# Feed-forward hidden activations transposed by DMA as 16-bit halves instead of on the tensor engine

A Trainium2 kernel in raw Bass, reviewed for correctness before it was run.

## The reference

~~~python
import jax, jax.numpy as jnp
from jax import lax
import numpy as np
D_MODEL = 1024
BATCH = 1
SEQ = 256
DEPTH = 2
HEAD_DIM = 64
A_Q_HEADS = 8
A_KV_HEADS = 2
B_GROUP_CFG = ((128, 1), (512, 4), (2048, 16))
B_HEADS_PER_GROUP = 4
B_GROUPS = len(B_GROUP_CFG)
B_HEADS = B_GROUPS * B_HEADS_PER_GROUP
POOL_WINDOWS = (2, 4, 8, 16)
POOL_GROUPS = len(POOL_WINDOWS)
POOL_GROUP_WIDTH = 128
POOL_WIDTH = POOL_GROUPS * POOL_GROUP_WIDTH
N_BRANCHES = 3
D_FF = ((-(-8 * D_MODEL // 3) + 255) // 256) * 256
GRID_W = 64
ROPE_THETA = 10000.0
BLOCK = 128
EPS = 1e-6
NEG_INF = -1e30
A_Q_WIDTH = A_Q_HEADS * HEAD_DIM
A_KV_WIDTH = A_KV_HEADS * HEAD_DIM
B_WIDTH = B_HEADS * HEAD_DIM
B_OUT_WIDTH = B_HEADS_PER_GROUP * HEAD_DIM
GATE_WIDTH = N_BRANCHES * D_MODEL
IN_WIDTH = A_Q_WIDTH + 2 * A_KV_WIDTH + 3 * B_WIDTH + POOL_WIDTH + GATE_WIDTH
SPLIT_POINTS = (
    A_Q_WIDTH,
    A_Q_WIDTH + A_KV_WIDTH,
    A_Q_WIDTH + 2 * A_KV_WIDTH,
    A_Q_WIDTH + 2 * A_KV_WIDTH + B_WIDTH,
    A_Q_WIDTH + 2 * A_KV_WIDTH + 2 * B_WIDTH,
    A_Q_WIDTH + 2 * A_KV_WIDTH + 3 * B_WIDTH,
    A_Q_WIDTH + 2 * A_KV_WIDTH + 3 * B_WIDTH + POOL_WIDTH,
)
RESID_SCALE = (2 * DEPTH) ** -0.5
kernel_name = 'hybrid_gated_axial_dilated_pool_encoder'
def rms_norm(x, g):
    xf = x.astype(jnp.float32)
    y = xf * lax.rsqrt(jnp.mean(xf * xf, axis=-1, keepdims=True) + EPS)
    return (y * g.astype(jnp.float32)).astype(x.dtype)
def rope_angles(pos, dim):
    inv = ROPE_THETA ** (-jnp.arange(0, dim, 2, dtype=jnp.float32) / dim)
    return pos.astype(jnp.float32)[:, None] * inv[None, :]
def apply_rope(x, ang):
    xf = x.astype(jnp.float32)
    x1, x2 = jnp.split(xf, 2, axis=-1)
    c = jnp.cos(ang)[None, :, None, :]
    s = jnp.sin(ang)[None, :, None, :]
    return jnp.concatenate([x1 * c - x2 * s, x2 * c + x1 * s], axis=-1).astype(x.dtype)
def apply_axial_rope(x, ang_row, ang_col):
    xr, xc = jnp.split(x, 2, axis=-1)
    return jnp.concatenate([apply_rope(xr, ang_row), apply_rope(xc, ang_col)], axis=-1)
def dense_gqa_blocked(q, k, v):
    b, s, hq, dh = q.shape
    hkv = k.shape[2]
    g = hq // hkv
    nb = s // BLOCK
    scale = dh ** -0.5
    qb = q.reshape(b, nb, BLOCK, hkv, g, dh).transpose(1, 0, 2, 3, 4, 5)
    def one_block(q_blk):
        sc = jnp.einsum('bqkgd,bskd->bkgqs', q_blk, k, preferred_element_type=jnp.float32) * scale
        p = jax.nn.softmax(sc, axis=-1)
        return jnp.einsum('bkgqs,bskd->bqkgd', p.astype(v.dtype), v)
    o = lax.map(one_block, qb)
    return o.transpose(1, 0, 2, 3, 4, 5).reshape(b, s, hq * dh)
def dilated_window_attention(q, k, v, dilation, half_span):
    b, s, h, dh = q.shape
    L = s // dilation
    nb = -(-L // BLOCK)
    lp = nb * BLOCK
    bd = b * dilation
    def to_sub(t):
        t = t.reshape(b, L, dilation, h, dh).transpose(0, 2, 1, 3, 4).reshape(bd, L, h, dh)
        return jnp.pad(t, ((0, 0), (0, lp - L), (0, 0), (0, 0)))
    def band(t):
        tp = jnp.pad(t, ((0, 0), (BLOCK, BLOCK), (0, 0), (0, 0)))
        return jnp.concatenate(
            [tp[:, i * BLOCK:i * BLOCK + lp].reshape(bd, nb, BLOCK, h, dh) for i in range(3)], axis=2)
    qb = to_sub(q).reshape(bd, nb, BLOCK, h, dh)
    kb = band(to_sub(k))
    vb = band(to_sub(v))
    sc = jnp.einsum('znqhd,znkhd->znhqk', qb, kb, preferred_element_type=jnp.float32) * (dh ** -0.5)
    blk = jnp.arange(nb)[:, None, None] * BLOCK
    qpos = blk + jnp.arange(BLOCK)[None, :, None]
    kpos = blk - BLOCK + jnp.arange(3 * BLOCK)[None, None, :]
    valid = (jnp.abs(qpos - kpos) <= half_span) & (kpos >= 0) & (kpos < L)
    sc = jnp.where(valid[None, :, None], sc, NEG_INF)
    m = jnp.max(sc, axis=-1, keepdims=True)
    p = jnp.exp(sc - m)
    den = jnp.sum(p, axis=-1, keepdims=True)
    o = jnp.einsum('znhqk,znkhd->znqhd', (p / den).astype(v.dtype), vb)
    lse = (m + jnp.log(den))[..., 0]
    o = o.reshape(b, dilation, lp, h, dh)[:, :, :L].transpose(0, 2, 1, 3, 4).reshape(b, s, h, dh)
    lse = lse.transpose(0, 1, 3, 2).reshape(b, dilation, lp, h)[:, :, :L]
    lse = lse.transpose(0, 2, 1, 3).reshape(b, s, h)
    return o, lse
def multiscale_pool(u, lin, scale):
    b, s, _ = u.shape
    uf = u.astype(jnp.float32).reshape(b, s, POOL_GROUPS, POOL_GROUP_WIDTH)
    cs = jnp.pad(lax.cumsum(uf, axis=1), ((0, 0), (1, 0), (0, 0), (0, 0)))
    t = jnp.arange(s)
    outs = []
    for gi, w in enumerate(POOL_WINDOWS):
        lo = jnp.clip(t - w // 2, 0, s)
        hi = jnp.clip(t + w - w // 2, 0, s)
        mean = (cs[:, hi, gi] - cs[:, lo, gi]) / (hi - lo).astype(jnp.float32)[None, :, None]
        outs.append(mean - uf[:, :, gi])
    pooled = jnp.stack(outs, axis=2).astype(u.dtype)
    mixed = jnp.einsum('bsgc,gcd->bsgd', pooled, lin)
    return mixed.reshape(b, s, POOL_WIDTH) * scale
def setup_inputs(seed: int = 0) -> dict:
    key = jax.random.key(seed)
    ks = jax.random.split(key, 19)
    f32 = jnp.float32
    def nrm(k, shape, fan_in):
        return jax.random.normal(k, shape, f32) * (fan_in ** -0.5)
    def gain(k, shape):
        return 1.0 + 0.02 * jax.random.normal(k, shape, f32)
    return {
        'x': jax.random.normal(ks[0], (BATCH, SEQ, D_MODEL), f32),
        'norm_mix': gain(ks[1], (DEPTH, D_MODEL)),
        'w_in': nrm(ks[2], (DEPTH, D_MODEL, IN_WIDTH), D_MODEL),
        'b_gate': 0.02 * jax.random.normal(ks[3], (DEPTH, GATE_WIDTH), f32),
        'qn_a': gain(ks[4], (DEPTH, HEAD_DIM)),
        'kn_a': gain(ks[5], (DEPTH, HEAD_DIM)),
        'qn_b': gain(ks[6], (DEPTH, HEAD_DIM)),
        'kn_b': gain(ks[7], (DEPTH, HEAD_DIM)),
        'pool_lin': nrm(ks[8], (DEPTH, POOL_GROUPS, POOL_GROUP_WIDTH, POOL_GROUP_WIDTH), POOL_GROUP_WIDTH),
        'pool_scale': gain(ks[9], (DEPTH, POOL_WIDTH)),
        'w_branch_a': nrm(ks[10], (DEPTH, A_Q_WIDTH, D_MODEL), A_Q_WIDTH),
        'w_branch_b': nrm(ks[11], (DEPTH, B_OUT_WIDTH, D_MODEL), B_OUT_WIDTH),
        'w_branch_c': nrm(ks[12], (DEPTH, POOL_WIDTH, D_MODEL), POOL_WIDTH),
        'w_out': nrm(ks[13], (DEPTH, D_MODEL, D_MODEL), D_MODEL) * RESID_SCALE,
        'norm_ffn': gain(ks[14], (DEPTH, D_MODEL)),
        'w_ffn_gate': nrm(ks[15], (DEPTH, D_MODEL, D_FF), D_MODEL),
        'w_ffn_up': nrm(ks[16], (DEPTH, D_MODEL, D_FF), D_MODEL),
        'w_ffn_down': nrm(ks[17], (DEPTH, D_FF, D_MODEL), D_FF) * RESID_SCALE,
    }
def reference(x, norm_mix, w_in, b_gate, qn_a, kn_a, qn_b, kn_b, pool_lin, pool_scale,
              w_branch_a, w_branch_b, w_branch_c, w_out, norm_ffn, w_ffn_gate, w_ffn_up, w_ffn_down):
    b, s, _ = x.shape
    rows = s // GRID_W
    row_idx = jnp.repeat(jnp.arange(rows), GRID_W)
    col_idx = jnp.tile(jnp.arange(GRID_W), rows)
    ang_row = rope_angles(row_idx, HEAD_DIM // 2)
    ang_col = rope_angles(col_idx, HEAD_DIM // 2)
    ang_seq = rope_angles(jnp.arange(s), HEAD_DIM)
    for l in range(DEPTH):
        h = rms_norm(x, norm_mix[l])
        z = h @ w_in[l]
        qa, ka, va, qb, kb, vb, uc, gz = jnp.split(z, SPLIT_POINTS, axis=-1)
        qa = apply_axial_rope(rms_norm(qa.reshape(b, s, A_Q_HEADS, HEAD_DIM), qn_a[l]), ang_row, ang_col)
        ka = apply_axial_rope(rms_norm(ka.reshape(b, s, A_KV_HEADS, HEAD_DIM), kn_a[l]), ang_row, ang_col)
        va = va.reshape(b, s, A_KV_HEADS, HEAD_DIM)
        ya = dense_gqa_blocked(qa, ka, va) @ w_branch_a[l]
        qb = apply_rope(rms_norm(qb.reshape(b, s, B_HEADS, HEAD_DIM), qn_b[l]), ang_seq)
        kb = apply_rope(rms_norm(kb.reshape(b, s, B_HEADS, HEAD_DIM), kn_b[l]), ang_seq)
        qb = qb.reshape(b, s, B_GROUPS, B_HEADS_PER_GROUP, HEAD_DIM)
        kb = kb.reshape(b, s, B_GROUPS, B_HEADS_PER_GROUP, HEAD_DIM)
        vb = vb.reshape(b, s, B_GROUPS, B_HEADS_PER_GROUP, HEAD_DIM)
        o_list, lse_list = [], []
        for gi, (window, dil) in enumerate(B_GROUP_CFG):
            o_g, lse_g = dilated_window_attention(qb[:, :, gi], kb[:, :, gi], vb[:, :, gi], dil, window // (2 * dil))
            o_list.append(o_g)
            lse_list.append(lse_g)
        wts = jax.nn.softmax(jnp.stack(lse_list, axis=0), axis=0)
        ob = jnp.einsum('gbsh,gbshd->bshd', wts.astype(x.dtype), jnp.stack(o_list, axis=0))
        yb = ob.reshape(b, s, B_OUT_WIDTH) @ w_branch_b[l]
        yc = multiscale_pool(uc, pool_lin[l], pool_scale[l]) @ w_branch_c[l]
        gates = jax.nn.sigmoid(gz + b_gate[l]).reshape(b, s, N_BRANCHES, D_MODEL)
        merged = gates[:, :, 0] * ya + gates[:, :, 1] * yb + gates[:, :, 2] * yc
        x = x + merged @ w_out[l]
        h2 = rms_norm(x, norm_ffn[l])
        x = x + (jax.nn.silu(h2 @ w_ffn_gate[l]) * (h2 @ w_ffn_up[l])) @ w_ffn_down[l]
    return x
_drawn_inputs = setup_inputs
def setup_inputs(seed=0):
    import zlib
    import numpy as np
    out = dict(_drawn_inputs(seed))
    spreads = {}
    factors = {'norm_mix': 7.331,
     'b_gate': 8.0,
     'qn_a': 8.0,
     'kn_a': 8.0,
     'qn_b': 8.0,
     'kn_b': 8.0,
     'pool_scale': 8.0,
     'norm_ffn': 4.945}
    for name, (base, spread) in spreads.items():
        noise = np.random.default_rng([zlib.crc32(name.encode()), seed]).standard_normal(out[name].shape)
        drawn = base * np.exp(spread * noise) if base else spread * noise
        out[name] = __import__('jax').numpy.asarray(drawn.astype(out[name].dtype))
    for name, factor in factors.items():
        out[name] = (out[name] * factor).astype(out[name].dtype)
    return out
~~~

## The kernel before

This version passed the check below.

Parts that the change does not touch are left out, as marked.

~~~python
from contextlib import ExitStack
import concourse.bass as bass
from concourse import mybir
F32 = mybir.dt.float32
F32R = mybir.dt.float32r
BF16 = mybir.dt.bfloat16
ALU = mybir.AluOpType
ACT = mybir.ActivationFunctionType
AX_X = mybir.AxisListType.X
P = 128
DEPTH, SEQ, D = 2, 256, 1024
HD = 64
EPS = 1e-6
NEG_INF = -1e30
MT = SEQ // P
KT = D // P
NC = 512
UK = 4
UNIT = UK * NC
D_FF = 2816
A_Q, A_KV, B_W, POOL_W = 512, 128, 768, 512
GROUPS, SLOTS = 3, 4
POOL_G = 4
Z_CHUNKS, GATE_CHUNK, POOL_CHUNK = 13, 7, 6
FC = D_FF // 256
KF = D_FF // P
RING = 4
FIRST_BYTE, SMALL_BYTES = 4224, 11168
U_Z = 0
U_C0, U_C1, U_A0, U_B, U_A1 = 26, 27, 28, 29, 30
U_OUT = 31
U_FFN = 35
U_DOWN = U_FFN + 2 * FC
UNITS = U_DOWN + 11
assert UNITS % RING == 0
QK_A_Q, QK_A_K, QK_B_Q, QK_B_K = 0, 512, 640, 1408
QK_W = 2176
VU_A, VU_B, VU_POOL = 0, 128, 896
VU_W = 1408
Z_PIECES = [
# ... lines 41 to 48 left out
REGIONS = [
# ... lines 50 to 56 left out
HEADS = 34
TURNED = len(REGIONS) * MT
QT_A_Q, QT_A_K, QT_B_Q, QT_B_K, QTILES = 0, 4, 5, 11, 17
PR_MIX, PR_FFN, PR_PS, PR_GAIN, PR_LIN = 0, 8, 16, 20, 20 + 4 * HD
PR_W = PR_LIN + POOL_G * P
ATT = 16
PAIRS = ATT // 2
PAIR_UNIT = 11
TURNS_BEFORE = {
# ... lines 66 to 69 left out
TURNS_WITHIN = {
# ... lines 71 to 76 left out
TURNS_FIRST = (0, U_A1, U_OUT + 3, U_FFN)
def pair_at(t, late):
    p, odd = divmod(t - PAIR_UNIT - late, 2)
    return p if 0 <= p < PAIRS and not odd else None
def turns_before(t):
    out = []
    p = pair_at(t, 1)
    if p is not None:
        out += [("probs", 2 * p), ("probs", 2 * p + 1)]
    out += TURNS_BEFORE.get(t, [])
    i, odd = divmod(t - U_FFN - 3, 2)
    if 0 <= i < FC and not odd:
        out.append(("hidden", i))
    return out
def turns_within(t):
    return TURNS_WITHIN.get(t, [])
QK_BATCH = [(0, 2), (2, 2), (4, 1), (5, 2), (7, 2), (9, 2), (11, 2), (13, 2), (15, 2)]
SCALED = ("mix_x", "mixed", "ffn_x")
SPLIT = ("o", "merged", "hidden")
PLAIN = ("qk", "probs", "pool")
X_BANKS = (4, 0)
def plan_banks():
# ... lines 99 to 108 left out
    for first, name in ((4, "C0"), (0, "C1"), (4, "A0"), (2, "B0"), (0, "B1"), (4, "A1"), (2, "W0"), (0, "W1")):
        pair(first, name)
    for i in range(FC):
        pair(2 * ((i + 1) % 2), f"f{i}")
    pair(X_BANKS[0], "D0")
    pair(X_BANKS[1], "D1")
    n = 0
    for t in range(UNITS):
        for b in turns_before(t) + turns_within(t):
            if b[0] != "o":
                order[6 + n % 2].append(b)
                n += 1
    assert n % 2 == 0
    use = {name: (b, k) for b, names in order.items() for k, name in enumerate(names)}
    return order, use, {b: len(names) for b, names in order.items()}
ORDER, USE, USES = plan_banks()
UNIT_ENDS = {(f"z{c}", 1): 2 * c + 1 for c in range(Z_CHUNKS)}
UNIT_ENDS |= {("C0", 1): U_C0, ("C1", 1): U_C1, ("A0", 1): U_A0, ("B1", 1): U_B, ("A1", 1): U_A1,
              ("W0", 1): U_OUT + 2, ("W1", 1): U_OUT + 3, ("D1", 1): U_DOWN + 10}
UNIT_ENDS |= {(f"f{i}", 1): U_FFN + 2 * i + 1 for i in range(FC)}
FULL = {name: n for b in ORDER for n, name in enumerate([x for x in ORDER[b] if x not in UNIT_ENDS])}
FULLS = {b: len([x for x in names if x not in UNIT_ENDS]) for b, names in ORDER.items()}
HI_TURNS = [b for t in range(UNITS) for b in turns_before(t) + turns_within(t) if b[0] in SCALED + SPLIT]
SCALED_TURNS = [b for b in HI_TURNS if b[0] in SCALED]
EARLY = {b: int(b >= 6) for b in range(8)}
EARLY_TURNS = 2
BEFORE = -1
VECTOR_LINKS = 12 + TURNED * 3 + ATT + 2 * MT + MT * FC
POOL_LINKS = 4 + TURNED
# ... lines 138 to 141 left out
def build(nc, x, stream, params, b_gate, eye, angles, pooling, mask, out):
# ... lines 143 to 145 left out
    with ExitStack() as ctx:
        def sb(name, shape, dt=F32, to=ctx):
            return to.enter_context(nc.sbuf_tensor(name, shape, dt))
        def sem(name):
            return ctx.enter_context(nc.semaphore(name))
# ... lines 151 to 163 left out
        par = sb("par", [P, PR_W])
        sb("align_gap", [P, (8 * UNIT - FIRST_BYTE - SMALL_BYTES) // 4])
        w_hi = sb("w_hi", [P, RING, UK, NC], F32R)
        with ExitStack() as shared:
            w_raw = sb("w_raw", [P, RING, UK, NC], F32, shared)
        w_lo = sb("w_lo", [P, RING, UK, NC], F32R)
        x_sb = sb("x_sb", [P, MT, D])
        aT_hi = sb("aT_hi", [P, KT, SEQ], F32R)
        aT_lo = sb("aT_lo", [P, KT, SEQ], F32R)
        qkT = sb("qkT", [P, QTILES, SEQ])
        probs = sb("probs", [P, 2, NC])
        probsT = sb("probsT", [P, 2, NC])
        scratch = sb("scratch", [P, 3 * NC])
        bias_sb = sb("bias_sb", [P, 2, NC])
        ident = sb("ident", [P, P])
        rope_c = sb("rope_c", [P, 4, MT, HD])
        pool_mat = sb("pool_mat", [P, MT, POOL_G, SEQ])
        mixT_hi = sb("mixT_hi", [P, POOL_G, SEQ], F32R)
        mixT_lo = sb("mixT_lo", [P, POOL_G, SEQ], F32R)
        oT_hi = sb("oT_hi", [P, 6, SEQ], F32R)
        oT_lo = sb("oT_lo", [P, 6, SEQ], F32R)
        with ExitStack() as mixer:
            with ExitStack() as early:
                zqk = sb("zqk", [P, MT, QK_W], F32, early)
            with ExitStack() as late:
                merged = sb("merged", [P, MT, D], F32, late)
                sb("late_gap", [P, QK_W - MT * D], F32, late)
                pooledT = sb("pooledT", [P, POOL_G, SEQ], F32, late)
            sb("late_room", [P, MT * QK_W], F32, mixer)
            zvu = sb("zvu", [P, MT, VU_W], F32, mixer)
            gates = sb("gates", [P, MT, 3 * D], F32, mixer)
        hT_hi = sb("hT_hi", [P, KF, SEQ], F32R)
        hT_lo = sb("hT_lo", [P, KF, SEQ], F32R)
        sg = sb("sg", [P, 2, MT, 256])
        hid = sb("hid", [P, 2, MT, 256])
        squares = gates[:, :, 0:QK_W]
        mask_f = gates[:, 1, D * 2:D * 2 + MT * NC]
        ident_b = mask_sb[:, 0:P]
        mask_m = [mask_sb[:, P + m * NC:P + (m + 1) * NC] for m in range(MT)]
        lin = par[:, PR_LIN:PR_W].rearrange("p (g d) -> p g d", g=POOL_G)
        gate_v3 = gates[:, :, :].rearrange("p m (b n c) -> p m b n c", b=3, n=2)
        bank = [ctx.enter_context(nc.psum_tensor(f"bank{b}", [P, NC], F32)) for b in range(8)]
# ... lines 206 to 227 left out
        head_norms = sem("head_norms")
        rotated = sem("rotated")
        x_sums = sem("x_sums")
        x_norm = sem("x_norm")
        max_ready = sem("max_ready")
        probs_ready = sem("probs_ready")
        gate_done = sem("gate_done")
        merged_ready = sem("merged_ready")
        sig_done = sem("sig_done")
        vchain = sem("vchain")
        pchain = sem("pchain")
        out_done = sem("out_done")
        def B(name):
            return bank[USE[name][0]]
        def wait_free(eng, lay, name):
            b, k = USE[name]
            eng.wait_ge(bank_free[b], lay * USES[b] + (k + 1 + EARLY[b]))
        def wait_full(eng, lay, name):
            if name in UNIT_ENDS:
                eng.wait_ge(unit_done, lay * UNITS + (RING + UNIT_ENDS[name] + 1))
            else:
                b = USE[name][0]
# ... lines 250 to 256 left out
        def free(ins, name):
            ins.then_inc(bank_free[USE[name][0]], 1)
        def wait_lo(eng, lay, name, former=False):
            n = SCALED_TURNS.index(name) + 1 + EARLY_TURNS - (len(SCALED_TURNS) if former else 0)
            eng.wait_ge(turn_lo, lay * len(SCALED_TURNS) + n)
        def turn_dest(name, hi):
            kind, i = name
            if kind in ("mix_x", "merged", "ffn_x"):
# ... lines 265 to 273 left out
        def turn_view(name, ap):
            kind, i = name
            if kind in ("mix_x", "merged", "ffn_x"):
                return ap.rearrange("p (k n) -> p k n", k=UK)
            if kind == "o":
                return ap.rearrange("p (k n) -> p k n", k=4) if i < 2 else \
                    ap[:, 0:2 * P].rearrange("p (k n) -> p k n", k=2)
            return ap.rearrange("p (k n) -> p k n", k=2)
        block = ctx.enter_context(nc.Block())
        xv = x.rearrange("b (p m) d -> (b p) m d", m=MT)
        @block.sync
        def _(sp):
            sp.dma_start(x_sb[:, :, 0:NC], xv[:, :, 0:NC]).then_inc(x0_loaded, 16)
            sp.dma_start(ident[:, :], eye).then_inc(eye_loaded, 16)
            with sp.Fori(0, DEPTH * UNITS // RING) as turn:
                for s in range(RING):
                    sp.wait_ge(unit_done, turn * RING + (s + 1))
                    sp.dma_start(w_raw[:, s, :, :].rearrange("p k n -> p (k n)"),
                                 stream_v[bass.ds((turn * RING + s) * P, P), :]
                                 ).then_inc(unit_landed[s], 16)
            ov = out.rearrange("b (p m) d -> (b p) m d", m=MT)
            for half, first in enumerate(X_BANKS):
                for m in range(MT):
                    sp.wait_ge(bank_free[first + m], DEPTH * USES[first + m] + 1)
                    cols = slice(NC * half, NC * half + NC)
                    sp.dma_start(ov[:, m, cols], x_sb[:, m, cols]).then_inc(out_done, 16)
            sp.wait_ge(out_done, 16 * 2 * MT)
        @block.gpsimd
        def _(pool):
            def load_gains(layer):
                pool.dma_start(par[:, 0:PR_GAIN], params_v[layer * P:layer * P + P, 0:PR_GAIN]
                               ).then_inc(gains_loaded, 16)
            def load_params(layer):
                pool.dma_start(par[:, PR_GAIN:PR_W], params_v[layer * P:layer * P + P, PR_GAIN:PR_W]
                               ).then_inc(params_loaded, 16)
            nc.gpsimd.memset(neg_half[:, :, :], -0.5).then_inc(half_ready, 1)
            load_gains(0)
            pool.dma_start(x_sb[:, :, NC:D], xv[:, :, NC:D]).then_inc(x1_loaded, 16)
            load_params(0)
            pool.dma_start(rope_c[:, :, :, :].rearrange("p k m d -> p (k m d)"), angles
                           ).then_inc(angles_loaded, 16)
            pool.dma_start(mask_f, mask).then_inc(mask_loaded, 16)
            pool.wait_ge(half_ready, 1)
            def power(lay, link, dst, src, mul, eps, signal):
                nc.gpsimd.tensor_scalar(dst[1], src, mul, eps, ALU.mult, ALU.add).then_inc(pchain, 1)
                pool.wait_ge(pchain, lay * POOL_LINKS + (link + 1))
                nc.gpsimd.tensor_tensor(dst[0], dst[1], dst[2], ALU.pow).then_inc(signal, 1)
            def x_norms(lay, which, link):
                pool.wait_ge(x_sums, lay * 8 + 4 * (which + 1))
                nc.gpsimd.tensor_tensor(sx[:, which, :], ssx[:, 0, :], ssx[:, 1, :], ALU.add
                                        ).then_inc(pchain, 1)
                pool.wait_ge(pchain, lay * POOL_LINKS + (link + 1))
                power(lay, link + 1, (rstd[:, which, :], sx[:, which, :], neg_half[:, 0, 0:MT]),
                      sx[:, which, :], 1.0 / D, EPS, x_norm)
            def load_bias(lay, g):
                if g >= 2:
                    for m in range(MT):
                        wait_emptied(pool, lay, (f"z{GATE_CHUNK + g - 2}", m))
                pool.dma_start(bias_sb[:, g % 2, :],
                               gate_v[lay * 6 + g:lay * 6 + g + 1, :].to_broadcast([P, NC])
                               ).then_inc(bias_loaded[g % 2], 16)
            for lay in range(DEPTH):
                load_bias(lay, 0)
                load_bias(lay, 1)
                if lay == 0:
                    pool.wait_ge(eye_loaded, 16)
                    nc.gpsimd.tensor_copy(mask_sb[:, 0:P], ident[:, :]).then_inc(mask_ready, 1)
                    pool.wait_ge(mask_loaded, 16)
                    nc.gpsimd.tensor_copy(mask_sb[:, P:], mask_f).then_inc(mask_ready, 1)
                x_norms(lay, 0, 0)
                if lay == 0:
                    pool.dma_start(pool_mat[:, :, :, :].rearrange("p m g n -> p (m g n)"), pooling
                                   ).then_inc(pooling_loaded, 16)
                n = 0
                for name, _, hs, first, _, _, _ in REGIONS:
                    mul, eps = (1.0, HD * EPS) if name[2] == "q" else (1.0 / HD, EPS)
                    for m in range(MT):
                        pool.wait_ge(head_sums, lay * TURNED + (n + 1))
                        h = slice(first, first + hs)
                        power(lay, 2 + n, (rs[:, m, h], rs_in[:, m, h], neg_half[:, m, h]),
                              ss[:, m, h], mul, eps, head_norms)
                        n += 1
                for g in range(2, 6):
                    load_bias(lay, g)
                x_norms(lay, 1, 2 + TURNED)
                wait_lo(pool, lay, ("ffn_x", 3))
                load_gains(min(lay + 1, DEPTH - 1))
                load_params(min(lay + 1, DEPTH - 1))
        @block.scalar
        def _(act):
            for b in range(0, 8):
                act.sem_inc(bank_free[b], 1)
            def split_first(lay):
                act.wait_ge(unit_landed[0], lay * (16 * UNITS // RING) + 16)
                for k in range(UK):
                    nc.scalar.activation(w_hi[:, 0, k, :], w_raw[:, 0, k, :], ACT.Copy).then_inc(first_hi, 1)
            def split(lay, j):
                act.wait_ge(unit_landed[j % RING], lay * (16 * UNITS // RING) + 16 * (j // RING + 1))
                nc.scalar.activation(w_hi[:, j % RING, :, :].rearrange("p k n -> p (k n)"),
                                     w_raw[:, j % RING, :, :].rearrange("p k n -> p (k n)"),
                                     ACT.Copy).then_inc(unit_hi, 1)
            def turn(lay, name):
                kind, i = name
                if kind in SCALED:
                    n = SCALED_TURNS.index(name)
                    wait_emptied(act, lay, name)
                    src = scratch[:, NC * (n % 2):NC * (n % 2) + NC]
                    nc.scalar.activation(turn_dest(name, True), turn_view(name, src), ACT.Copy
                                         ).then_inc(turn_hi, 1)
                    return
                wait_full(act, lay, name)
                if kind in SPLIT:
                    nc.scalar.activation(turn_dest(name, True), turn_view(name, B(name)[:, :]), ACT.Copy
                                         ).then_inc(turn_hi, 1)
                elif kind == "qk":
                    first, k = QK_BATCH[i]
                    free(nc.scalar.activation(qkT[:, first:first + k, :].rearrange("p k n -> p (k n)"),
                                              B(name)[:, 0:k * SEQ], ACT.Copy), name)
                elif kind == "probs":
                    free(nc.scalar.activation(probsT[:, i % 2, :], B(name)[:, :], ACT.Copy), name)
                else:
                    free(nc.scalar.activation(pooledT[:, 2 * i:2 * i + 2, :].rearrange("p k n -> p (k n)"),
                                              B(name)[:, :], ACT.Copy), name)
            def softmax_exp(lay, i):
                act.wait_ge(max_ready, lay * ATT + (i + 1))
                if i < 8:
                    m, h = i // 4, 4 * (i % 2) + 2 * (i // 2 % 2)
# ... lines 401 to 411 left out
            def x_squares(lay, m, half):
                room = (probs, probsT)[half][:, m, :]
                nc.scalar.activation(room, x_sb[:, m, NC * half:NC * half + NC], ACT.Square,
                                     accum_out=ssx[:, half, m:m + 1]).then_inc(x_sums, 1)
            act.wait_ge(half_ready, 1)
            nc.scalar.activation(table_warm[:, :], neg_half[:, 0, 0:MT], ACT.Exp)
            act.wait_ge(x0_loaded, 16)
            for i in range(EARLY_TURNS):
                turn(BEFORE, ("mix_x", i))
            for lay in range(DEPTH):
                for t in range(UNITS):
# ... lines 423 to 432 left out
                    if t in (25, 26):
                        n = t - 25
                        for m in range(MT):
                            wait_emptied(act, lay, (f"z{Z_CHUNKS - 2 + n}", m))
                            nc.scalar.activation(gate_v3[:, m, :, n, :], gate_v3[:, m, :, n, :],
                                                 ACT.Sigmoid).then_inc(gate_done, 1)
                    for name in turns_within(t):
                        turn(lay, name)
                    if t == 0:
                        for half in range(2):
                            for m in range(MT):
                                b = X_BANKS[half] + m
                                act.wait_ge(bank_free[b], lay * USES[b] + 1)
                                if half == 1:
                                    act.wait_ge(x1_loaded, 16)
                                x_squares(lay, m, half)
                    if t % 2 == 1 and t // 2 <= POOL_CHUNK:
                        c = t // 2
                        if c == 0:
                            act.wait_ge(x_norm, lay * 2 + 1)
                        if c == 4:
                            act.wait_ge(mask_ready, 2)
                        for m in range(MT):
                            wait_full(act, lay, (f"z{c}", m))
                            for off, w, to, at in Z_PIECES[c]:
                                dst = (zqk if to == "qk" else zvu)[:, m, at:at + w]
# ... lines 459 to 470 left out
                    if t in (U_OUT + 3, U_FFN):
                        half = t - U_OUT - 3
                        for m in range(MT):
                            wait_emptied(act, lay, (f"W{half}", m))
                            x_squares(lay, m, half)
                    i, odd = divmod(t - U_FFN, 2)
                    if 0 <= i < FC and odd:
                        if i == 0:
                            act.wait_ge(x_norm, lay * 2 + 2)
                        for m in range(MT):
                            wait_full(act, lay, (f"f{i}", m))
                            nc.scalar.activation(sg[:, i % 2, m, :], B((f"f{i}", m))[:, 0:256], ACT.Sigmoid,
                                                 scale=rstd[:, 1, m:m + 1]).then_inc(sig_done, 1)
        @block.vector
        def _(dve):
# ... lines 486 to 490 left out
            def after(lay, n):
                dve.wait_ge(vchain, lay * VECTOR_LINKS + n)
            def split(lay, j):
                dve.wait_ge(unit_hi, lay * (UNITS - 1) + j)
                w = [a[:, j % RING, :, :].rearrange("p k n -> p (k n)") for a in (w_lo, w_raw, w_hi)]
                nc.vector.tensor_tensor(w[0], w[1], w[2].bitcast(F32), ALU.subtract).then_inc(unit_lo, 1)
            def split_first(lay):
                for k in range(UK):
                    dve.wait_ge(first_hi, lay * UK + (k + 1))
                    nc.vector.tensor_tensor(w_lo[:, 0, k, :], w_raw[:, 0, k, :], w_hi[:, 0, k, :].bitcast(F32),
                                            ALU.subtract).then_inc(first_lo, 1)
            def scale_turn(lay, name):
                kind, i = name
                n = SCALED_TURNS.index(name)
                wait_full(dve, lay, name)
                if lay is not BEFORE:
                    dve.wait_ge(turn_lo, lay * len(SCALED_TURNS) + (n + EARLY_TURNS - 1))
                if kind == "mixed":
                    gain = par[:, PR_PS + 2 * i:PR_PS + 2 * i + 2].unsqueeze(2).to_broadcast([P, 2, SEQ])
# ... lines 510 to 513 left out
                dst = turn_view(name, scratch[:, NC * (n % 2):NC * (n % 2) + NC])
                free(nc.vector.tensor_tensor(dst, src, gain, ALU.mult), name)
            def low_turn(lay, name):
                n = HI_TURNS.index(name)
                dve.wait_ge(turn_hi, lay * len(HI_TURNS) + (n + 1 + EARLY_TURNS))
                hi = turn_dest(name, True).bitcast(F32)
                if name[0] in SCALED:
                    k = SCALED_TURNS.index(name)
                    src = scratch[:, NC * (k % 2):NC * (k % 2) + NC]
                    nc.vector.tensor_tensor(turn_dest(name, False), turn_view(name, src), hi, ALU.subtract
                                            ).then_inc(turn_lo, 1)
                else:
                    ins = nc.vector.tensor_tensor(turn_dest(name, False), turn_view(name, B(name)[:, :]), hi,
                                                  ALU.subtract)
                    free(ins, name)
            def turns(lay, names):
                names = [n for n in names if n[0] in SCALED + SPLIT]
                for name in names:
                    if name[0] in SCALED:
                        scale_turn(lay, name)
                for name in names:
# ... lines 535 to 550 left out
            def rotate(lay, n, region, m, tables):
                _, col, hs, first, k, chunk, _ = region
                W = hs * HD
                z = zqk[:, m, col:col + W]
                t2 = scratch[:, 0:W]
                wait_emptied(dve, lay, (f"z{chunk}", m))
                nc.vector.tensor_reduce(ss[:, m, first:first + hs],
                                        squares[:, m, col:col + W].rearrange("p (h d) -> p h d", d=HD), AX_X,
# ... lines 559 to 561 left out
                else:
                    wait_lo(dve, lay, ("mix_x", 3))
                r = 2 if k < 2 else 1
                w = HD // (2 * r)
# ... lines 566 to 580 left out
            def norm_rotated(lay, n, region, m):
                _, col, hs, first = region[:4]
                z = zqk[:, m, col:col + hs * HD].rearrange("p (h d) -> p h d", d=HD)
                after(lay, turned_by[n])
                dve.wait_ge(head_norms, lay * TURNED + (n + 1))
                nc.vector.tensor_tensor(z, z, rs[:, m, first:first + hs].unsqueeze(2).to_broadcast([P, hs, HD]),
                                        ALU.mult).then_inc(rotated, 1)
            def row_max(lay, i):
                wait_full(dve, lay, ("s", i))
                k = 2 if i < 8 else 1
                nc.vector.tensor_reduce(neg_max[:, 2 * i:2 * i + k],
                                        B(("s", i))[:, :].rearrange("p (h n) -> p h n", h=k), AX_X, ALU.max,
                                        negate=True).then_inc(max_ready, 1)
            def norm_probs(lay, i):
                if i < 8:
                    m, h, k, w = i // 4, 4 * (i % 2) + 2 * (i // 2 % 2), 2, SEQ
                else:
                    m, h, k, w = (i - 8) // 4, 8 + i % 4, 1, NC
                wait_emptied(dve, lay, ("s", i))
                r = link(nc.vector.reciprocal(rden[:, m, h:h + k], den[:, m, h:h + k]))
                after(lay, r)
# ... lines 602 to 605 left out
            def merge(lay, branch, n, written, scratch_read):
                names = [("ABC"[branch] + str(n), m) for m in range(MT)]
                for m in range(MT):
                    wait_full(dve, lay, names[m])
                    if branch == 2:
                        dve.wait_ge(gate_done, lay * 4 + (2 * n + m + 1))
                        to = merged[:, m, NC * n:NC * n + NC]
                    else:
                        if scratch_read[m]:
                            dve.wait_ge(*scratch_read[m])
                        to = scratch[:, NC * m:NC * m + NC]
                    gate = gates[:, m, D * branch + NC * n:D * branch + NC * n + NC]
# ... lines 618 to 620 left out
                for m in range(MT):
                    wait_emptied(dve, lay, names[m])
                    if written[n][m] is None:
                        wait_emptied(dve, lay, (f"C{n}", m))
                    else:
                        after(lay, written[n][m])
# ... lines 627 to 634 left out
            def add_x(lay, name, n):
                for m in range(MT):
                    wait_full(dve, lay, (name, m))
                    part = x_sb[:, m, NC * n:NC * n + NC]
                    free(nc.vector.tensor_tensor(part, B((name, m))[:, :], part, ALU.add), (name, m))
            dve.wait_ge(gains_loaded, 16)
            turns(BEFORE, [("mix_x", i) for i in range(EARLY_TURNS)])
            for lay in range(DEPTH):
# ... lines 643 to 645 left out
                for t in range(UNITS):
# ... lines 647 to 650 left out
                    if t == U_DOWN + 7:
                        dve.wait_ge(gains_loaded, lay * 16 + 32)
                    turns(lay, turns_before(t))
                    if t == 0:
# ... lines 655 to 664 left out
                    if t == 1:
                        dve.wait_ge(angles_loaded, 16)
                        dve.wait_ge(params_loaded, lay * 16 + 16)
                        tables = rope_tables(lay)
                    for r, region in enumerate(REGIONS):
# ... lines 670 to 677 left out
                    if odd and GATE_CHUNK <= c < Z_CHUNKS:
                        g = c - GATE_CHUNK
                        if g == 0:
                            dve.wait_ge(head_sums, lay * TURNED + TURNED)
                        dve.wait_ge(bias_loaded[g % 2], lay * 48 + 16 * (g // 2 + 1))
                        for m in range(MT):
                            wait_full(dve, lay, (f"z{c}", m))
                            free(nc.vector.scalar_tensor_tensor(
                                gates[:, m, NC * g:NC * g + NC], B((f"z{c}", m))[:, :], rstd[:, 0, m:m + 1],
# ... lines 687 to 693 left out
                    if t == U_OUT + 3:
                        add_x(lay, "W1", 1)
                    i, odd = divmod(t - U_FFN, 2)
                    if 0 <= i < FC and odd:
                        made = []
                        for m in range(MT):
                            dve.wait_ge(sig_done, lay * 2 * FC + (2 * i + m + 1))
                            made.append(link(nc.vector.scalar_tensor_tensor(
                                scratch[:, 2 * NC + 256 * m:2 * NC + 256 * m + 256], B((f"f{i}", m))[:, 0:256],
                                rstd[:, 1, m:m + 1], sg[:, i % 2, m, :], ALU.mult, ALU.mult)))
                        for m in range(MT):
                            after(lay, made[m])
                            free(nc.vector.scalar_tensor_tensor(
                                hid[:, i % 2, m, :], B((f"f{i}", m))[:, 256:NC], rstd[:, 1, m:m + 1],
                                scratch[:, 2 * NC + 256 * m:2 * NC + 256 * m + 256], ALU.mult, ALU.mult),
                                (f"f{i}", m))
                    if t == U_DOWN + 5:
                        add_x(lay, "D0", 0)
                    if t == U_DOWN + 10:
                        add_x(lay, "D1", 1)
                assert links[0] == VECTOR_LINKS, links[0]
        @block.tensor
        def _(pe):
            pe.sem_inc(unit_done, RING)
            def rows(lay, t, name, m, src, tiles, wk, first, final, opening=False):
                tok = slice(P * m, P * m + P)
                o, slot = B((name, m))[:, :], t % RING
                if first:
                    wait_free(pe, lay, (name, m))
                if opening and t:
                    pe.wait_ge(unit_hi, lay * (UNITS - 1) + t)
                for i, k in enumerate(tiles):
                    if opening and not t:
# ... lines 727 to 733 left out
                if opening and t:
                    pe.wait_ge(unit_lo, lay * (UNITS - 1) + t)
                for i, k in enumerate(tiles):
                    if opening and not t:
# ... lines 738 to 742 left out
                return last
            def columns(lay, t, name, src, tiles, first, final, wk=0):
                rows(lay, t, name, 0, src, tiles, wk, first, final, opening=wk == 0)
                if wk == 0 and t not in TURNS_FIRST:
                    for turn in turns_within(t):
                        transposes(lay, turn)
                return rows(lay, t, name, 1, src, tiles, wk, first, final)
            def transposes(lay, name):
                kind, i = name
                if kind == "o":
                    return
                b = B(name)
                wait_free(pe, lay, name)
                def turn(at, src):
                    return nc.tensor.transpose(b[:, at:at + P], src, ident[:, :])
                if kind in ("mix_x", "ffn_x"):
                    half, m = divmod(i, 2)
                    if kind == "mix_x" and half == 0:
                        if lay is not BEFORE:
                            wait_emptied(pe, lay, ("D0", m))
                    elif kind == "mix_x":
# ... lines 764 to 775 left out
                elif kind == "qk":
                    first, k = QK_BATCH[i]
                    region = (0, 0, 1, 2, 3, 3, 4, 4, 5)[i]
                    pe.wait_ge(rotated, lay * TURNED + 2 * (region + 1))
                    for j in range(k):
                        for m in range(MT):
                            last = turn(P * (2 * j + m), zqk[:, m, P * (first + j):P * (first + j + 1)])
                elif kind == "probs":
                    pe.wait_ge(probs_ready, lay * ATT + (i + 1))
                    for c in range(4):
                        at = 2 * (c % 2) + c // 2 if i < 8 else c
                        last = turn(P * at, probs[:, i % 2, P * c:P * c + P])
                elif kind == "hidden":
                    for m in range(MT):
                        wait_emptied(pe, lay, (f"f{i}", m))
                    for k in range(2):
                        for m in range(MT):
                            last = turn(P * (2 * k + m), hid[:, i % 2, m, P * k:P * k + P])
                elif kind == "pool":
                    if i == 0:
                        pe.wait_ge(pooling_loaded, 16)
                        for m in range(MT):
                            wait_emptied(pe, lay, (f"z{POOL_CHUNK}", m))
                    for g in (2 * i, 2 * i + 1):
                        for m in range(MT):
                            last = nc.tensor.matmul(b[:, SEQ * (g % 2):SEQ * (g % 2) + SEQ],
                                                    zvu[:, m, VU_POOL + P * g:VU_POOL + P * g + P],
                                                    pool_mat[:, m, g, :], start=(m == 0), stop=(m == MT - 1))
                else:
                    wait_emptied(pe, lay, ("pool", i))
                    for g in (2 * i, 2 * i + 1):
                        last = nc.tensor.matmul(b[:, SEQ * (g % 2):SEQ * (g % 2) + SEQ], lin[:, g, :],
# ... lines 808 to 869 left out
            for lay in range(DEPTH):
                for t in range(UNITS):
# ... lines 872 to 898 left out
                    elif t < U_FFN:
# ... lines 900 to 903 left out
                        last = columns(lay, t, f"W{n}", aT, range(UK * half, UK * half + UK), half == 0, half == 1)
                    elif t < U_DOWN:
                        i, half = divmod(t - U_FFN, 2)
                        if i == 0:
                            for m in range(MT):
                                wait_lo(pe, lay, ("ffn_x", 2 * half + m))
                        last = columns(lay, t, f"f{i}", aT, range(UK * half, UK * half + UK), half == 0, half == 1)
                    else:
                        q = t - U_DOWN
                        if q < 5:
                            for i in (2 * q, 2 * q + 1):
                                wait_emptied(pe, lay, ("hidden", i))
                            last = columns(lay, t, "D0", hT, range(UK * q, UK * q + UK), q == 0, False)
                        elif q == 5:
                            wait_emptied(pe, lay, ("hidden", FC - 1))
                            columns(lay, t, "D0", hT, (20, 21), False, True)
                            last = columns(lay, t, "D1", hT, (20, 21), True, False, wk=2)
                        else:
                            q -= 6
                            last = columns(lay, t, "D1", hT, range(UK * q, UK * q + UK), False, q == 4)
                    last.then_inc(unit_done, 1)
def constants():
    import numpy as np
    tok = np.stack([2 * np.arange(P) + m for m in range(MT)])
    flat = tok.reshape(-1)
# ... lines 929 to 990 left out
def kernel(**inputs):
# ... lines 992 to 1006 left out
    for name, a in host.items():
        arrays[f"in_{name}_dram"] = a
        args.append(nc.dram_tensor(f"in_{name}_dram", a.shape, mybir.dt.from_np(a.dtype), kind="ExternalInput").ap())
    args.append(nc.dram_tensor("out_0_dram", (1, SEQ, D), F32, kind="ExternalOutput").ap())
# ... lines 1011 to 1014 left out
~~~

## The change

The change takes the 11 hidden-activation transposes of each layer off the tensor engine and frees their turns in PSUM banks 6 and 7. GpSimd splits each fp32 word of `hid` into two uint16 planes in `halves`, the sync queue transposes the planes into `turned` with one DMA per chunk, and GpSimd interleaves them back into fp32 in `hT_raw`. ScalarE and VectorE then form `hT_hi` and `hT_lo` from SBUF, two units later than before. The new buffers share space with `qkT` and `hT_lo`, and the sync weight loop is unrolled so that the transposes can sit between the weight loads.

~~~diff
--- before.py
+++ after.py
@@ -3,8 +3,9 @@
 from concourse import mybir
 F32 = mybir.dt.float32
 F32R = mybir.dt.float32r
 BF16 = mybir.dt.bfloat16
+U16 = mybir.dt.uint16
 ALU = mybir.AluOpType
 ACT = mybir.ActivationFunctionType
 AX_X = mybir.AxisListType.X
 P = 128
@@ -83,9 +84,9 @@
     p = pair_at(t, 1)
     if p is not None:
         out += [("probs", 2 * p), ("probs", 2 * p + 1)]
     out += TURNS_BEFORE.get(t, [])
-    i, odd = divmod(t - U_FFN - 3, 2)
+    i, odd = divmod(t - U_FFN - 5, 2)
     if 0 <= i < FC and not odd:
         out.append(("hidden", i))
     return out
 def turns_within(t):
@@ -114,12 +115,11 @@
     pair(X_BANKS[1], "D1")
     n = 0
     for t in range(UNITS):
         for b in turns_before(t) + turns_within(t):
-            if b[0] != "o":
+            if b[0] not in ("o", "hidden"):
                 order[6 + n % 2].append(b)
                 n += 1
-    assert n % 2 == 0
     use = {name: (b, k) for b, names in order.items() for k, name in enumerate(names)}
     return order, use, {b: len(names) for b, names in order.items()}
 ORDER, USE, USES = plan_banks()
 UNIT_ENDS = {(f"z{c}", 1): 2 * c + 1 for c in range(Z_CHUNKS)}
@@ -169,8 +169,11 @@
         w_lo = sb("w_lo", [P, RING, UK, NC], F32R)
         x_sb = sb("x_sb", [P, MT, D])
         aT_hi = sb("aT_hi", [P, KT, SEQ], F32R)
         aT_lo = sb("aT_lo", [P, KT, SEQ], F32R)
+        with ExitStack() as shared:
+            halves = sb("halves", [P, 2, MT, 2, 256], U16, shared)
+            turned = sb("turned", [P, 2, MT, 2, 2, P], U16, shared)
         qkT = sb("qkT", [P, QTILES, SEQ])
         probs = sb("probs", [P, 2, NC])
         probsT = sb("probsT", [P, 2, NC])
         scratch = sb("scratch", [P, 3 * NC])
@@ -192,8 +195,10 @@
             sb("late_room", [P, MT * QK_W], F32, mixer)
             zvu = sb("zvu", [P, MT, VU_W], F32, mixer)
             gates = sb("gates", [P, MT, 3 * D], F32, mixer)
         hT_hi = sb("hT_hi", [P, KF, SEQ], F32R)
+        with ExitStack() as shared:
+            hT_raw = sb("hT_raw", [P, KF, SEQ], F32, shared)
         hT_lo = sb("hT_lo", [P, KF, SEQ], F32R)
         sg = sb("sg", [P, 2, MT, 256])
         hid = sb("hid", [P, 2, MT, 256])
         squares = gates[:, :, 0:QK_W]
@@ -233,8 +238,12 @@
         probs_ready = sem("probs_ready")
         gate_done = sem("gate_done")
         merged_ready = sem("merged_ready")
         sig_done = sem("sig_done")
+        halves_ready = sem("halves_ready")
+        halves_turned = [sem(f"halves_turned{b}") for b in range(2)]
+        raw_ready = sem("raw_ready")
+        hidden_ready = sem("hidden_ready")
         vchain = sem("vchain")
         pchain = sem("pchain")
         out_done = sem("out_done")
         def B(name):
@@ -284,14 +293,26 @@
         @block.sync
         def _(sp):
             sp.dma_start(x_sb[:, :, 0:NC], xv[:, :, 0:NC]).then_inc(x0_loaded, 16)
             sp.dma_start(ident[:, :], eye).then_inc(eye_loaded, 16)
-            with sp.Fori(0, DEPTH * UNITS // RING) as turn:
-                for s in range(RING):
-                    sp.wait_ge(unit_done, turn * RING + (s + 1))
-                    sp.dma_start(w_raw[:, s, :, :].rearrange("p k n -> p (k n)"),
-                                 stream_v[bass.ds((turn * RING + s) * P, P), :]
-                                 ).then_inc(unit_landed[s], 16)
+            def turn_hidden(lay, i):
+                n = lay * FC + i
+                sp.wait_ge(halves_ready, 2 * (n + 1))
+                if i >= 2:
+                    sp.wait_ge(raw_ready, 2 * (n - 1))
+                b = i % 2
+                sp.dma_start_transpose(turned[:, b, :, :, :, :].rearrange("p m h k t -> p (m h k) t"),
+                                       halves[:, b, :, :, :].rearrange("p m h f -> p (m h f)")
+                                       ).then_inc(halves_turned[b], 16)
+            for u in range(0, DEPTH * UNITS):
+                s = u % RING
+                sp.wait_ge(unit_done, u + 1)
+                sp.dma_start(w_raw[:, s, :, :].rearrange("p k n -> p (k n)"), stream_v[u * P:u * P + P, :]
+                             ).then_inc(unit_landed[s], 16)
+                lay, t = divmod(u - RING, UNITS)
+                i, odd = divmod(t - U_FFN - 2, 2)
+                if lay >= 0 and 0 <= i < FC and not odd:
+                    turn_hidden(lay, i)
             ov = out.rearrange("b (p m) d -> (b p) m d", m=MT)
             for half, first in enumerate(X_BANKS):
                 for m in range(MT):
                     sp.wait_ge(bank_free[first + m], DEPTH * USES[first + m] + 1)
@@ -331,8 +352,24 @@
                         wait_emptied(pool, lay, (f"z{GATE_CHUNK + g - 2}", m))
                 pool.dma_start(bias_sb[:, g % 2, :],
                                gate_v[lay * 6 + g:lay * 6 + g + 1, :].to_broadcast([P, NC])
                                ).then_inc(bias_loaded[g % 2], 16)
+            def hidden_halves(lay, i):
+                b = i % 2
+                for m in range(MT):
+                    wait_emptied(pool, lay, (f"f{i}", m))
+                both = hid[:, b, :, :].bitcast(U16).rearrange("p m (f h) -> p m f h", h=2)
+                for h in range(2):
+                    nc.gpsimd.tensor_copy(halves[:, b, :, h, :], both[:, :, :, h]).then_inc(halves_ready, 1)
+            def hidden_whole(lay, i):
+                b = i % 2
+                uses = (FC + 1 - b) // 2
+                pool.wait_ge(halves_turned[b], 16 * (lay * uses + i // 2 + 1))
+                both = hT_raw[:, 2 * i:2 * i + 2, :].bitcast(U16).rearrange("p k (m t h) -> p k m t h", m=MT, h=2)
+                for h in range(2):
+                    nc.gpsimd.tensor_copy(both[:, :, :, :, h],
+                                          turned[:, b, :, h, :, :].rearrange("p m k t -> p k m t")
+                                          ).then_inc(raw_ready, 1)
             for lay in range(DEPTH):
                 load_bias(lay, 0)
                 load_bias(lay, 1)
                 if lay == 0:
@@ -358,8 +395,11 @@
                 x_norms(lay, 1, 2 + TURNED)
                 wait_lo(pool, lay, ("ffn_x", 3))
                 load_gains(min(lay + 1, DEPTH - 1))
                 load_params(min(lay + 1, DEPTH - 1))
+                for i in range(FC):
+                    hidden_halves(lay, i)
+                    hidden_whole(lay, i)
         @block.scalar
         def _(act):
             for b in range(0, 8):
                 act.sem_inc(bank_free[b], 1)
@@ -378,8 +418,13 @@
                     n = SCALED_TURNS.index(name)
                     wait_emptied(act, lay, name)
                     src = scratch[:, NC * (n % 2):NC * (n % 2) + NC]
                     nc.scalar.activation(turn_dest(name, True), turn_view(name, src), ACT.Copy
+                                         ).then_inc(turn_hi, 1)
+                    return
+                if kind == "hidden":
+                    act.wait_ge(raw_ready, 2 * (lay * FC + i + 1))
+                    nc.scalar.activation(turn_dest(name, True), hT_raw[:, 2 * i:2 * i + 2, :], ACT.Copy
                                          ).then_inc(turn_hi, 1)
                     return
                 wait_full(act, lay, name)
                 if kind in SPLIT:
@@ -521,8 +566,11 @@
                     k = SCALED_TURNS.index(name)
                     src = scratch[:, NC * (k % 2):NC * (k % 2) + NC]
                     nc.vector.tensor_tensor(turn_dest(name, False), turn_view(name, src), hi, ALU.subtract
                                             ).then_inc(turn_lo, 1)
+                elif name[0] == "hidden":
+                    raw = hT_raw[:, 2 * name[1]:2 * name[1] + 2, :]
+                    nc.vector.tensor_tensor(turn_dest(name, False), raw, hi, ALU.subtract).then_inc(hidden_ready, 1)
                 else:
                     ins = nc.vector.tensor_tensor(turn_dest(name, False), turn_view(name, B(name)[:, :]), hi,
                                                   ALU.subtract)
                     free(ins, name)
@@ -700,8 +748,10 @@
                             dve.wait_ge(sig_done, lay * 2 * FC + (2 * i + m + 1))
                             made.append(link(nc.vector.scalar_tensor_tensor(
                                 scratch[:, 2 * NC + 256 * m:2 * NC + 256 * m + 256], B((f"f{i}", m))[:, 0:256],
                                 rstd[:, 1, m:m + 1], sg[:, i % 2, m, :], ALU.mult, ALU.mult)))
+                        if i >= 2:
+                            dve.wait_ge(halves_ready, 2 * (lay * FC + i - 1))
                         for m in range(MT):
                             after(lay, made[m])
                             free(nc.vector.scalar_tensor_tensor(
                                 hid[:, i % 2, m, :], B((f"f{i}", m))[:, 256:NC], rstd[:, 1, m:m + 1],
@@ -748,9 +798,9 @@
                         transposes(lay, turn)
                 return rows(lay, t, name, 1, src, tiles, wk, first, final)
             def transposes(lay, name):
                 kind, i = name
-                if kind == "o":
+                if kind in ("o", "hidden"):
                     return
                 b = B(name)
                 wait_free(pe, lay, name)
                 def turn(at, src):
@@ -784,14 +834,8 @@
                     pe.wait_ge(probs_ready, lay * ATT + (i + 1))
                     for c in range(4):
                         at = 2 * (c % 2) + c // 2 if i < 8 else c
                         last = turn(P * at, probs[:, i % 2, P * c:P * c + P])
-                elif kind == "hidden":
-                    for m in range(MT):
-                        wait_emptied(pe, lay, (f"f{i}", m))
-                    for k in range(2):
-                        for m in range(MT):
-                            last = turn(P * (2 * k + m), hid[:, i % 2, m, P * k:P * k + P])
                 elif kind == "pool":
                     if i == 0:
                         pe.wait_ge(pooling_loaded, 16)
                         for m in range(MT):
@@ -910,13 +954,12 @@
                         last = columns(lay, t, f"f{i}", aT, range(UK * half, UK * half + UK), half == 0, half == 1)
                     else:
                         q = t - U_DOWN
                         if q < 5:
-                            for i in (2 * q, 2 * q + 1):
-                                wait_emptied(pe, lay, ("hidden", i))
+                            pe.wait_ge(hidden_ready, lay * FC + 2 * q + 2)
                             last = columns(lay, t, "D0", hT, range(UK * q, UK * q + UK), q == 0, False)
                         elif q == 5:
-                            wait_emptied(pe, lay, ("hidden", FC - 1))
+                            pe.wait_ge(hidden_ready, lay * FC + FC)
                             columns(lay, t, "D0", hT, (20, 21), False, True)
                             last = columns(lay, t, "D1", hT, (20, 21), True, False, wk=2)
                         else:
                             q -= 6
~~~

## The check

The check is the build for the chip, then a run in the instruction-level simulator with its race detector on. The run must end, and the outputs must be finite and agree with the reference within bounds. The ways it can end:

A. it passes
B. a data race: two accesses to the same memory (SBUF, PSUM or DRAM) that nothing orders, a PSUM bank conflict among them
C. a semaphore race: a wait that different increments can meet, or an increment or clear that is not ordered with a wait and can change what the wait sees
D. deadlock or hang: instructions wait on each other for ever, whether the build finds the cycle, the simulator stops, or the run times out
E. NaN or inf turns up in an output or on the way
F. wrong values: finite, but they differ from the reference by more than the check allows
G. a read of memory that was never written or still holds another tile's data, or an access out of bounds
H. the build refuses the kernel: no space, an operand or instruction that the hardware rules do not allow, or a check of the builder such as low-precision accumulation
I. the chip stops the program with an error

## The review, before the run

**Least trusted: the transpose instruction.** `sp.dma_start_transpose(...)` takes a [128, 1024] uint16 source in SBUF and a [128, 8, 128] destination. The Trainium skill's DMA page asks for HWDGE issue, an SBUF destination, a 2-byte dtype, a partition count that is a multiple of 16 and 32-byte alignment.
- The issuer is SP, and 128 partitions qualify.
- Offsets are multiples of 2 KiB from a 16 KiB-aligned base, so alignment holds.
- The page names bf16 and fp16 for the dtype, so uint16 depends on whether the builder tests size or type.
- The code needs `out[p, c, t] = in[t, 128c + p]`. Column `m*512 + h*256 + k*128 + p` then lands in block `(m h k)`, as the `turned` view expects.
- `bitcast(U16)` must double the last dimension. Earlier visible bitcasts kept the element size.

**Layout.** `hT_raw` as `p k (m t h)` receives `turned` as `p k m t`. That matches the old `P * (2 * k + m)` placement. Uint16 values survive a copy through fp32 exactly, so the bits are kept.

**`hid`.** Pool reads after `wait_emptied` on both `m`. VectorE rewrites slot `i % 2` after `halves_ready >= 2*(lay*FC+i-1)`, which is chunk i-2 finished. At layer 1, i < 2, the chain `raw_ready` → ScalarE → `turn_hi` → VectorE covers chunks 9 and 10.

**`halves`.** Pool refills a slot only after its own wait on `halves_turned[b]` for the former use. The targets use `uses` of 6 and 5. Even chunks reach 96 in layer 0 and start at 112 in layer 1; odd chunks reach 80 and start at 96. Each semaphore has one DMA in flight.

**`turned`.** Before chunk n, SP waits for `raw_ready >= 2*(n-1)`, so chunk n-2 has been read. For layer 1, i < 2, `unit_done` carries the order through `hidden_ready`.

**Overlay on `qkT`.** `halves` and `turned` take its first 8192 bytes.
- Pool writes only after f0 is emptied, which follows all of PE's score matmuls.
- The next layer's ScalarE writes to `qkT` follow its wait for `raw_ready` 22.

**`hT_raw` over `hT_lo`.** The subtraction is in place at equal element size, as with `w_raw` and `w_lo`. Layer 1 writes follow f0 of layer 1, hence all D0 and D1 reads. PE's targets `lay*FC+2q+2` and `lay*FC+FC` match one increment per chunk.

**Interleaved Pool writes.** The two `h` copies write disjoint bytes, so they need no wait between them.

**Deadlock.** `turn_hidden(i)` sits after load `U_FFN+6+2i`, which itself waits for unit `U_FFN+2+2i`. It needs f_i emptied, at VectorE step `U_FFN+2i+1`.
- That step first waits for hidden i-2, whose transpose comes after load `U_FFN+2i+2` on SP.
- The ring lets VectorE need at most load `U_FFN+2i+4` by then, which precedes `turn_hidden(i-1)`. The chain goes backwards only.
- Chunk 10 is transposed after unit `U_DOWN`, consumed at `U_DOWN+3` and needed at `U_DOWN+5`.
- Pool issues the next gains and params before its hidden loop, so VectorE's wait at `U_DOWN+7` is met.

**Dropped parity assert.** Removing 11 turns makes the count odd. The final two turns must be the early ones, `mix_x` 0 and 1, which swap to banks 7 and 6. Each is still last in its bank, so the early wait is `-USES + USES + 1 = 1`. The visible formulas use `USES[b]` per bank, so unequal counts do no harm.

**Unrolled loads.** `unit_done >= u+1` equals the old loop's `turn*RING+s+1`; slots and addresses agree.

**Numerics.** The hi/lo split sees the same fp32 values as before.

The ordering closes everywhere it can be read. The remaining risk is builder acceptance and block order in the transpose.

A 63%, B 5%, C 2%, D 4%, E 2%, F 7%, G 2%, H 14%, I 1%.

Forecast: A

## The result

The version failed with a data race.

~~~text
RaceCondition: Single-core race (core 0)
WRITE(scratch) without proper synchronization with prior op READ(scratch) which is DVE instruction #249, but this WRITE is only synchronized with DVE instructions through #248.
Prior Instruction I-2083 : DVE TensorScalarPtr wait:S[vchain]>=69 out=[dt.float32@hid_set:[[1024, 128], [1, 256]]] in=[dt.float32@bank2_set+256:[[512, 128], [1, 256]], dt.float32@rstd_set+2:[[4, 128], [1, 1]], dt.float32@scratch_set+1024:[[1536, 128], [1, 256]]] op0=AluOpType.mult reverse0=False op1=AluOpType.mult reverse1=False apply_transpose=False is_tensor_scalar_addr=False is_scalar_tensor_tensor=True is_tensor_tensor_scan=False negate_second_output=False  update:S[bank_free2]++1
Current Instruction I-2091 : DVE TensorScalarPtr wait:S[sig_done]>=3 out=[dt.float32@scratch_set+1024:[[1536, 128], [1, 256]]] in=[dt.float32@bank0_set:[[512, 128], [1, 256]], dt.float32@rstd_set+2:[[4, 128], [1, 1]], dt.float32@sg_set+512:[[1024, 128], [1, 256]]] op0=AluOpType.mult reverse0=False op1=AluOpType.mult reverse1=False apply_transpose=False is_tensor_scalar_addr=False is_scalar_tensor_tensor=True is_tensor_tensor_scan=False negate_second_output=False  update:S[vchain]++1
~~~

## The repair

A later version passed the same check. Against the failing version:

~~~diff
--- before.py
+++ after.py
@@ -740,18 +740,20 @@
                     if t == U_OUT + 2:
                         add_x(lay, "W0", 0)
                     if t == U_OUT + 3:
                         add_x(lay, "W1", 1)
                     i, odd = divmod(t - U_FFN, 2)
                     if 0 <= i < FC and odd:
                         made = []
                         for m in range(MT):
                             dve.wait_ge(sig_done, lay * 2 * FC + (2 * i + m + 1))
+                            if i:
+                                wait_emptied(dve, lay, (f"f{i - 1}", m))
                             made.append(link(nc.vector.scalar_tensor_tensor(
                                 scratch[:, 2 * NC + 256 * m:2 * NC + 256 * m + 256], B((f"f{i}", m))[:, 0:256],
                                 rstd[:, 1, m:m + 1], sg[:, i % 2, m, :], ALU.mult, ALU.mult)))
                         if i >= 2:
                             dve.wait_ge(halves_ready, 2 * (lay * FC + i - 1))
                         for m in range(MT):
                             after(lay, made[m])
                             free(nc.vector.scalar_tensor_tensor(
                                 hid[:, i % 2, m, :], B((f"f{i}", m))[:, 256:NC], rstd[:, 1, m:m + 1],
~~~

## Why

**The fault.** The feed-forward step keeps an intermediate in `scratch[:, 2 * NC + 256 * m:2 * NC + 256 * m + 256]`. The index has no `i`, so every chunk reuses the same two slices. In each chunk, VectorE's first pair of instructions writes the slices and its second pair reads them to form `hid`. `after(lay, made[m])` orders the read behind its own chunk's write. Nothing in that block orders the next chunk's write behind this read.

**What ordered it before.** `turns(lay, turns_before(t))` runs ahead of the block. With `divmod(t - U_FFN - 3, 2)`, the hidden turn at `t = U_FFN + 2i + 1` is chunk i-1. Its `low_turn` waited on `turn_hi`. ScalarE gave that after `wait_full` on the transposes, and PE transposed only after `wait_emptied(pe, lay, (f"f{i}", m))` for that chunk. The increment behind that wait is the `free(...)` on the `hid` instruction, which is the reader of `scratch`. VectorE therefore learned, through ScalarE and PE, that its own read had finished.

**What the change did.** `divmod(t - U_FFN - 5, 2)` makes the hidden turn at that step chunk i-2. The new chain through `halves_ready`, `halves_turned`, `raw_ready` and `turn_hi` starts from the emptied `f` banks, but of a chunk one too old. The other paths do not help:
- `f` pairs alternate between banks 2, 3 and 0, 1, so PE's reuse of a bank for chunk i proves at most that chunk i-2 was emptied.
- `dve.wait_ge(halves_ready, 2 * (lay * FC + i - 1))` stands after the `scratch` writes, and its count also covers only chunks up to i-2.

**The message.** `sig_done>=3` equals `lay * 2 * FC + (2 * i + m + 1)` at layer 0, i = 1, m = 0. That write goes to offset 1024, which is `2 * NC`, with input from bank 0 (f1).
- The prior instruction waits `vchain>=69`. `VECTOR_LINKS` is 12 + 36 + 16 + 4 + 22 = 90, and the last 22 links belong to this block, so 69 is the first link of chunk 0.
- It reads bank 2 (f0) and `scratch` at 1024, and updates `bank_free2`.
- At `U_FFN + 3` no hidden turn exists yet, because the first now falls at `U_FFN + 5`.
- VectorE is proven only through #248. That fits the m = 1 scratch write of chunk 0, which the m = 1 `hid` instruction waited for. The numbering itself cannot be counted out, since code is left out.

The same gap holds by reading for every i ≥ 1. The run stopped at the first.

**The repair.** `wait_emptied(dve, lay, (f"f{i - 1}", m))`, placed before the write, makes VectorE wait for the `bank_free` increment on the exact instruction that read slice m. That is a real completion wait for the right chunk, so it cures the race. The holder is an earlier VectorE instruction, so the wait cannot block for ever. `if i:` skips chunk 0, which has no f(-1). For layer 1 the hidden turns of the earlier layer already cover chunk 10. No other line differs, so the uint16 transpose, the overlays and the new semaphores passed unchanged.

**Not settled.** The body of `wait_emptied` is among the lines left out; that it waits on the `bank_free` count that `free(...)` raises is inferred from its use. Whether a second `scratch` slot would also have passed was not run.

## On a chip

Harm on a chip looks unlikely. The Trainium skill's PSUM page calls the VectorE queue strict FIFO, and in the reported pair, by the code, the m = 1 `hid` instruction at least stands between the read and the overwriting write. The skill's Vector engine page measured unsynchronised read-after-write, with stale data removed by one intervening instruction, but not this write-after-read, and no chip run is shown.

## The review in hindsight

The review listed `hid`, `halves`, `turned`, the `qkT` overlay and `hT_raw`, then said "The ordering closes everywhere it can be read." It never listed `scratch`, though the changed block both writes and reads it. Of the VectorE writes that the removed PE transposes had ordered in this block, it checked only those to the buffer they read, `hid`. They also told VectorE that the whole `hid` instruction had finished, its `scratch` input included.

The needed fact was already in the review: "That step first waits for hidden i-2". It was used only to rule out deadlock. Set beside `scratch[:, 2 * NC + 256 * m:...]`, an index with no `i`, it shows that chunk i overwrites what this wait does not prove chunk i-1 has finished reading. The lines involved are printed: the -3 to -5 shift, the two instruction pairs, the place of the `halves_ready` wait after the first pair, and the bank alternation in `plan_banks`. The race got 5%. The largest share of the doubt, 14%, went to a refused build, and the least trusted line was the transpose instruction, which the repaired version runs unchanged.

## What to carry to other kernels

When a change delays or reroutes a hand-off, list every buffer the old hand-off ordered by side effect, including private temporaries of the engine that waited. For each, compare the number of slots in its index with how many trips back the remaining waits prove complete: one slot needs the previous trip. Program order on VectorE did not satisfy the race detector here, so for a temporary reused on the same engine, look for a wait that proves its last reader finished, directly or through other engines.
